# A change to a kernel

A Trainium2 kernel in raw Bass. Each change is traced through the code before it is run; then its result is given, and at the end why.

## The inputs

From the reference program:

~~~python
D_MODEL = 1024
BATCH = 1
SEQ = 1024
DEPTH = 1
DEC_BATCH = 8
DEC_SEQ = 4
PAST_LEN = 1024
PAGE_SIZE = 128
HEAD_DIM = 64
NSA_HEADS = 8
NSA_GROUPS = 2
NSA_HPG = NSA_HEADS // NSA_GROUPS
RET_HEADS = 4
RET_DK = 64
RET_DV = 64
MEM_HEADS = 4
N_MEM = 256
CMP_BLK = 32
CMP_STRIDE = 16
CMP_HID = 256
SLC_BLK = 64
N_SEL = 16
WINDOW = 512
Q_BLK = 128
RET_CHUNK = 128
N_EXPERTS = 32
TOP_K = 4
D_FF = 1024
SWIGLU_LIMIT = 7.0
SWIGLU_ALPHA = 1.702
MOE_BLK = 128
EPS = 1e-6
NEG = -1e30
BIG = 1e9
ROPE_BASE = 10000.0
SLC_RATIO = SLC_BLK // CMP_STRIDE
CMP_OVL = CMP_BLK // CMP_STRIDE - 1
NSA_Q_COLS = NSA_HEADS * HEAD_DIM
NSA_KV_COLS = 2 * NSA_GROUPS * HEAD_DIM
NSA_GATE_COLS = 3 * NSA_HEADS
RET_QK_COLS = RET_HEADS * RET_DK
RET_V_COLS = RET_HEADS * RET_DV
MEM_Q_COLS = MEM_HEADS * HEAD_DIM
SPLIT_SIZES = (NSA_Q_COLS, NSA_KV_COLS, NSA_KV_COLS, NSA_KV_COLS, NSA_GATE_COLS,
               RET_QK_COLS, RET_QK_COLS, RET_V_COLS, RET_V_COLS, MEM_Q_COLS)
~~~

The reference program's inputs, by name, type and shape:

~~~text
x_prompt: float32 [1, 1024, 1024]
x_sample: float32 [8, 4, 1024]
mem_prompt: float32 [1, 256, 1024]
cache_cmp_kv: float32 [1, 80, 128, 2, 2, 64]
cache_slc_kv: float32 [1, 80, 128, 2, 2, 64]
cache_win_kv: float32 [1, 8, 512, 2, 2, 64]
state_ret: float32 [1, 8, 4, 64, 64]
cache_mem_kv: float32 [1, 8, 256, 2, 4, 64]
page_table: int32 [8, 8]
norm1_g: float32 [1, 1024]
w_in: float32 [1, 1024, 2584]
q_norm_g: float32 [1, 64]
k_norm_cmp_g: float32 [1, 64]
k_norm_slc_g: float32 [1, 64]
k_norm_win_g: float32 [1, 64]
cmp_pe_k: float32 [1, 32, 64]
cmp_w1_k: float32 [1, 2048, 256]
cmp_w2_k: float32 [1, 256, 64]
cmp_pe_v: float32 [1, 32, 64]
cmp_w1_v: float32 [1, 2048, 256]
cmp_w2_v: float32 [1, 256, 64]
ret_norm_g: float32 [1, 64]
mem_norm_g: float32 [1, 1024]
w_mem_kv: float32 [1, 1024, 512]
mem_q_norm_g: float32 [1, 64]
mem_k_norm_g: float32 [1, 64]
w_out: float32 [1, 1024, 1024]
norm2_g: float32 [1, 1024]
w_router: float32 [1, 1024, 32]
b_router: float32 [1, 32]
w_up: float32 [1, 32, 1024, 2048]
b_up: float32 [1, 32, 2048]
w_down: float32 [1, 32, 1024, 1024]
b_down: float32 [1, 32, 1024]
~~~

## The kernel

This version passes the check below. Parts that the changes do not touch are left out, as marked.

~~~python
import concourse.bass as bass
from concourse import mybir
from contextlib import ExitStack
ALU = mybir.AluOpType
ACT = mybir.ActivationFunctionType
AX = mybir.AxisListType
F32 = mybir.dt.float32
BF16 = mybir.dt.bfloat16
I32 = mybir.dt.int32
P = 128
D = 1024
KC = D // P
S = 1024
PT = S // P
DB, QS = 8, 4
SR = DB * QS
T = S + SR
NT = PT + 1
HD = 64
G, HPG = 2, 4
NMEM = 256
MT = NMEM // P
IN = 2584
CQ, CKC, CKS, CKW, CGT, CRQ, CRK, CRV, CRG, CMQ = 0, 512, 768, 1024, 1280, 1304, 1560, 1816, 2072, 2328
EPS = 1e-6
NEG = -1e30
NCMP = 63
HID = 256
PAGES, PAGE = 8, 128
POOL_PAGES = (1, 4, 7)
ACT_PAGES = (2, 5)
# ... lines 32 to 43 left out
def shape_tables():
# ... lines 45 to 84 left out
    ds = np.zeros((P, 4, SR))
# ... lines 86 to 112 left out
    early = ("ident", "cos", "sin", "dmaskT", "xi", "zeta", "decay", "quarter", "part", "expert", "blk")
# ... lines 114 to 127 left out
class Ctx:
    pass
def rows(t):
# ... lines 131 to 139 stand in the diff
    pg = lambda t: 4 * min(t, NT) + max(t - NT, 0)
    with ExitStack() as ctx:
# ... lines 142 to 148 stand in the diff
        xnT = [sb(f"xnT{j}", [P, KC, P]) for j in range(2)]
        nrm = sb("nrm", [P, D])
        tr = sb("rotary_t", [P, 2, 512])
        rot, kz = k.rot, k.kz
        z = [sb(f"z{j}", [P, IN]) for j in range(2)]
# ... lines 154 to 162 left out
        zp = [ps(f"zp{j}", [P, 512]) for j in range(2)]
# ... lines 164 to 167 left out
        s_w = [sem(f"w_in_loaded{n}") for n in range(len(SL) + 1)]
        s_x = sem("x_loaded")
        s_xss, s_xms, s_xrt, s_xs = sem("x_squares_summed"), sem("x_mean_square"), sem("x_root"), sem("xs_ready")
        s_xT, s_xnT = sem("xT_done"), sem("xnT_ready")
        s_zmm, s_zev = sem("z_done"), sem("z_evicted")
        s_hsq, s_hms, s_hrt, s_nrm, s_rot = sem("head_squares"), sem("head_mean_square"), sem("head_root"), sem("nrm_ready"), sem("rot_ready")
        s_pt, s_ptev = sem("post_transposed"), sem("post_evicted")
        s_sT, s_sTm, s_o, s_R = sem("ret_scores"), sem("ret_scores_masked"), sem("ret_out"), sem("ret_state_updated")
        s_pool = sem("z_parts_copied")
        s_row = sem("even_heads_done")
        s_out = [sem(f"z_stored{j}") for j in range(2)]
# ... lines 179 to 183 left out
        stored = lambda t: 16 * sum(nout(u) for u in range(t % 2, t + 1, 2))
# ... lines 185 to 187 left out
        def _(sp):
# ... lines 189 to 192 left out
            wv = i["w_in"][0].rearrange("(c p) n -> p c n", p=P)
            def load_w(n):
                c0, cn = SL[n]
# ... lines 196 to 211 left out
            sp.dma_start(k.pages[:], i["page_table"].rearrange("(o b) p -> o (b p)", o=1)).then_inc(s_c, 16)
            for n in range(3, len(SL)):
                load_w(n)
            for t in range(NA):
# ... lines 216 to 221 left out
                if t == NT - 1:
                    sp.wait_ge(s_zmm, zs(NT - 1) + 1)
# ... lines 224 to 229 stand in the diff
                flat = lambda a: a.rearrange("l b s k g d -> (l b s) (k g d)")
                if t < PT:
                    sp.dma_start(flat(o["cmp_p"])[t * P:(t + 1) * P], zz[:, CKC:CKC + 256]).then_inc(so, 16)
                    sp.dma_start(flat(o["slc_p"])[t * P:(t + 1) * P], zz[:, CKS:CKS + 256]).then_inc(so, 16)
                    if t >= 4:
                        sp.dma_start(flat(o["win_p"])[(t - 4) * P:(t - 3) * P], zz[:, CKW:CKW + 256]).then_inc(so, 16)
                elif t == PT:
                    sp.dma_start(flat(o["cmp_s"]), zz[:R, CKC:CKC + 256]).then_inc(so, 16)
                    sp.dma_start(flat(o["slc_s"]), zz[:R, CKS:CKS + 256]).then_inc(so, 16)
                    ws = o["win_s"].rearrange("l b s k g d -> (l b) s (k g d)")
# ... lines 240 to 245 stand in the diff
        @block.gpsimd
        def _(pool):
            for t in range(NA):
                R, zz = rows(t), z[t % 2]
                pool.wait_ge(s_zev, zs(t + 1))
                if t < NT:
                    nc.gpsimd.tensor_copy(k.vs[:R, t, :], zz[:R, CKS + 128:CKS + 256])
                    nc.gpsimd.tensor_copy(k.vw[:R, t, :], zz[:R, CKW + 128:CKW + 256])
                    nc.gpsimd.tensor_copy(k.rg[:R, t, :], zz[:R, CRG:CRG + 256])
                    if t == PT:
                        nc.gpsimd.tensor_copy(k.rvs[:], zz[:R, CRV:CRV + 256])
# ... lines 257 to 262 stand in the diff
            def pre(t):
                R = rows(t)
                pe.wait_ge(s_xs, t + 1)
                if t >= 1:
                    pe.wait_ge(s_xnT, 2 * t)
                for c in range(KC):
                    mm = nc.tensor.transpose(xT[c // 4][:, c % 4, :R], xs[:R, c * P:(c + 1) * P], ident[:R, :R])
                mm.then_inc(s_xT, 1)
            def project(t):
                R = rows(t)
                pe.wait_ge(s_xnT, 2 * t + 2)
                for n, (c0, cn) in enumerate(slices(t)):
                    s = zs(t) + n
                    if t == 0:
                        pe.wait_ge(s_w[n], 16)
                    if t == NT and n == 0:
                        pe.wait_ge(s_w[len(SL)], 16)
                    if s >= 2:
                        pe.wait_ge(s_zev, s - 1)
                    ww = w if t < NT else wm
                    for c in range(KC):
                        mm = nc.tensor.matmul(zp[s % 2][:R, :cn], xnT[t % 2][:, c, :R], ww[:, c, c0:c0 + cn],
                                              start=(c == 0), stop=(c == KC - 1))
                    mm.then_inc(s_zmm, 1)
                    for step in steps(t, n):
                        if step == 1 and t + 1 < NA:
# ... lines 289 to 294 stand in the diff
                if g >= 2:
                    pe.wait_ge(s_ptev, g - 1)
                for m, src in enumerate(srcs):
                    mm = nc.tensor.transpose(pt[g % 2][:, m, :R], src, ident[:R, :R])
                mm.then_inc(s_pt, 1)
            def post(t, step):
                R, zz = rows(t), z[t % 2]
                if step == 2:
                    pe.wait_ge(s_nrm, t + 1)
                    if t >= NT:
                        turn(t, 0, [zz[:, 0:128], zz[:, 128:256]])
                        return
                    turn(t, 0, [nrm[:R, c * P:(c + 1) * P] for c in range(4)])
                    turn(t, 1, [zz[:R, CKS:CKS + 128], zz[:R, CKW:CKW + 128], nrm[:R, 768:896], nrm[:R, 896:1024]])
                if t >= NT:
                    return
                if step == 3:
                    pe.wait_ge(s_rot, t + 1)
                    turn(t, 2, [rot[:R, 0:128], rot[:R, 128:256], qxi[:R, 0:128], qxi[:R, 128:256]])
                    turn(t, 3, [rot[:R, 256:384], rot[:R, 384:512]])
                if t < PT and step == 4:
                    retention_scores(t)
                if t < PT and step == 5:
                    retention_out(t)
            def retention_scores(t):
                pe.wait_ge(s_ptev, pg(t) + 4)
# ... lines 321 to 328 left out
            def retention_out(t):
                zz = z[t % 2]
# ... lines 331 to 337 left out
                for h in range(4):
                    b = 64 * (h % 2)
                    v = zz[:, CRV + h * 64:CRV + h * 64 + 64]
                    mm = nc.tensor.matmul(oR[b:b + 64, 256 + 64 * (h // 2):320 + 64 * (h // 2)], kz[:, h * 64:h * 64 + 64], v,
                                          start=True, stop=True)
                mm.then_inc(s_o, 1)
# ... lines 344 to 350 stand in the diff
            def pre(t):
                R = rows(t)
                act.wait_ge(s_x, 16 * (t + 1))
                if t >= 1:
                    act.wait_ge(s_xT, t)
                nc.scalar.activation(xs[:R, :], xb[:R, :], ACT.Square, accum_out=xss[:R, t:t + 1]).then_inc(s_xss, 1)
                act.wait_ge(s_xms, t + 1)
                nc.scalar.activation(xss[:R, 2 * NA + t:2 * NA + t + 1], xss[:R, NA + t:NA + t + 1], ACT.Sqrt).then_inc(s_xrt, 1)
            def evict_z(t):
                R, zz = rows(t), z[t % 2]
                for n, (c0, cn) in enumerate(slices(t)):
                    s = zs(t) + n
                    act.wait_ge(s_zmm, s + 1)
                    if n == 0 and t >= 2:
                        act.wait_ge(s_out[t % 2], stored(t - 2))
                        act.wait_ge(s_pool, t - 1)
                        if t - 2 < PT:
                            act.wait_ge(s_o, t - 1)
                        else:
                            act.wait_ge(s_pt, pg(t - 1))
                            act.wait_ge(s_rot, min(t - 1, NT))
                    nc.scalar.copy(zz[:R, c0:c0 + cn], zp[s % 2][:R, :cn]).then_inc(s_zev, 1)
                    if n == 0 and t + 1 < NA:
                        pre(t + 1)
# ... lines 375 to 380 stand in the diff
                if t >= 1:
                    act.wait_ge(s_pt, pg(t - 1) + (2 if t - 1 < NT else 1))
                if t < NT:
                    nc.scalar.activation(nrm[:R, 0:512], zz[:R, CQ:CQ + 512], ACT.Square)
                    nc.scalar.activation(nrm[:R, 512:640], zz[:R, CKS:CKS + 128], ACT.Square)
                    nc.scalar.activation(nrm[:R, 640:768], zz[:R, CKW:CKW + 128], ACT.Square)
                    nc.scalar.activation(nrm[:R, 768:1024], zz[:R, CMQ:CMQ + 256], ACT.Square).then_inc(s_hsq, 1)
                else:
                    nc.scalar.activation(nrm[:, 0:256], zz[:, 0:256], ACT.Square).then_inc(s_hsq, 1)
                act.wait_ge(s_hms, t + 1)
                nc.scalar.activation(hss[:R, 1, :], hss[:R, 0, :], ACT.Sqrt).then_inc(s_hrt, 1)
            def evict_post(t, step):
                R = rows(t)
                tk = slice(t * P, t * P + R)
                g = pg(t)
                if step == 2:
                    act.wait_ge(s_pt, g + 1)
                    if t >= NT:
                        nc.scalar.copy(k.mkT[:, :, (t - NT) * P:(t - NT + 1) * P], pt[g % 2][:, 0:2, :]).then_inc(s_ptev, 1)
                        return
                    nc.scalar.activation(k.qT[:, :, tk], pt[g % 2][:, :, :R], ACT.Copy, scale=gq[:, 0:1]).then_inc(s_ptev, 1)
                    act.wait_ge(s_pt, g + 2)
                    q = pt[(g + 1) % 2]
                    nc.scalar.copy(k.ksT[:, tk], q[:, 0, :R])
                    nc.scalar.copy(k.kwT[:, tk], q[:, 1, :R])
                    nc.scalar.activation(k.mqT[:, :, tk], q[:, 2:4, :R], ACT.Copy, scale=gq[:, 1:2]).then_inc(s_ptev, 1)
                if step == 3 and t < NT:
                    act.wait_ge(s_pt, g + 3)
                    nc.scalar.copy(k.rT[:, 0:4, :R], pt[g % 2][:, :, :R]).then_inc(s_ptev, 1)
                    act.wait_ge(s_pt, g + 4)
                    nc.scalar.copy(k.rT[:, 4:6, :R], pt[(g + 1) % 2][:, 0:2, :R]).then_inc(s_ptev, 1)
            act.wait_ge(s_one, 1)
            nc.scalar.activation(xss[:, 2 * NA:2 * NA + 1], hss[:, 0, 0:1], ACT.Sqrt)
            pre(0)
            for t in range(NA):
                if t == 1:
# ... lines 417 to 423 stand in the diff
        def _(dve):
            n_dc = [0]
            def link(ins):
                n_dc[0] += 1
                ins.then_inc(s_dc, 1)
                dve.wait_ge(s_dc, n_dc[0])
            def pre(t):
                R = rows(t)
                dve.wait_ge(s_xss, t + 1)
                nc.vector.tensor_scalar(xss[:R, NA + t:NA + t + 1], xss[:R, t:t + 1], 1.0 / D, EPS, ALU.mult, ALU.add).then_inc(s_xms, 1)
                dve.wait_ge(s_xrt, t + 1)
                link(nc.vector.reciprocal(xss[:R, 3 * NA + t:3 * NA + t + 1], xss[:R, 2 * NA + t:2 * NA + t + 1]))
                nc.vector.tensor_scalar(xs[:R, :], xb[:R, :], xss[:R, 3 * NA + t:3 * NA + t + 1], None, ALU.mult).then_inc(s_xs, 1)
                dve.wait_ge(s_xT, t + 1)
                if t >= 2:
                    dve.wait_ge(s_zmm, zs(t - 1))
                for h in range(2):
                    nc.vector.tensor_tensor(xnT[t % 2][:, 4 * h:4 * h + 4, :R], xT[h][:, :, :R],
                                            bc(gx[:, 0 if t < NT else 1, 4 * h:4 * h + 4], R), ALU.mult).then_inc(s_xnT, 1)
            def norm(t):
                R, zz = rows(t), z[t % 2]
# ... lines 445 to 472 left out
                src = zz[:R, CRQ:CRQ + 512].rearrange("p (h x) -> p h x", x=32)
# ... lines 474 to 485 left out
            def retention(t):
                dve.wait_ge(s_sT, t + 1)
                nc.vector.tensor_tensor(sTm, sTp[:], C[:, at["dmaskT"]].rearrange("p (h n) -> p h n", h=4), ALU.mult).then_inc(s_sTm, 1)
                dve.wait_ge(s_o, t + 1)
                nc.vector.tensor_copy(k.oret[:, t, :], oR[:, 0:256])
                for pair in range(2):
                    for a in range(2):
                        own = slice(64 * a, 64 * a + 64)
                        state = Rbd[pair][own, own]
                        ins = nc.vector.scalar_tensor_tensor(out=state, in0=state, scalar=C[own, at["decay"]][:, pair:pair + 1],
                                                             in1=oR[own, 256 + 64 * pair:320 + 64 * pair], op0=ALU.mult, op1=ALU.add)
                ins.then_inc(s_R, 1)
# ... lines 498 to 502 left out
            for t in range(NA):
# ... lines 504 to 508 left out
                if t + 1 < NA:
                    pre(t + 1)
                if 1 <= t <= PT:
                    retention(t - 1)
# ... lines 513 to 519 stand in the diff
    with ExitStack() as ctx:
# ... lines 521 to 535 stand in the diff
        sTm = of_k[:SR, 1536 + NT * 256:1536 + NT * 256 + 4 * SR].rearrange("p (h n) -> p h n", h=4)
        vz = of_v[:SR, 1024:3072].rearrange("p (h b d) -> p h b d", h=4, b=DB)
        st = of_v[:, 3072:4096].rearrange("p (i b d) -> p i b d", i=2, b=DB)
# ... lines 539 to 541 left out
        dram_state = lambda ap: ap[0].rearrange("b (i a) d e -> (a d) i b e", a=2)
        raw, sq, rt = sb("kc_raw", [P, 252]), sb("kc_sq", [P, 252]), sb("kc_rt", [P, 252])
        tp = [ps(f"ctp{j}", [P, 4, P]) for j in range(3)]
# ... lines 545 to 553 stand in the diff
        s_m, s_g = sem("hidden_done"), sem("gelu_done")
        s_k, s_v = sem("kc_done"), sem("vc_done")
        s_raw, s_sq, s_mean, s_ms, s_rt, s_kc, s_vc = (sem("kc_raw_copied"), sem("kc_squared"), sem("kc_mean_done"),
            sem("kc_mean_square"), sem("kc_root"), sem("kc_ready"), sem("vc_ready"))
        s_dc = sem("cmp_dve_chain")
        s_l, s_z, s_q, s_rs, s_rm, s_ro, s_rd = (sem("state_loaded"), sem("qxi_zeroed"), sem("qxi_spread"), sem("s_ret_scores"),
                                                 sem("s_ret_masked"), sem("s_ret_out"), sem("s_ret_delta"))
        s_sg, s_rms, s_rrt, s_st, s_out, s_gt = (sem("silu_sigmoid"), sem("ret_mean_square"), sem("ret_root"), sem("state_updated"),
# ... lines 562 to 566 left out
        for op, gi, kv in SEQ:
            if op == "T":
                first_t[gi, kv] = nt_
                nt_ += SRC[gi][1] * G
            if op == "M":
                first_m[gi, kv] = nm_
                nm_ += 2
        by_phase = lambda ap: ap.rearrange("p (r n) -> p n r", r=8)
        in_order = lambda t: t[:].rearrange("p a b -> p (a b)").rearrange("p (n r) -> p n r", r=8)
# ... lines 576 to 604 stand in the diff
            sp.wait_ge(s_st, 1)
# ... lines 606 to 623 stand in the diff
                nb = SRC[gi][1]
                if op == "T":
                    for m in range(nT(gi)):
                        n = first_t[gi, kv] + m
                        if n % 2 == 1:
# ... lines 629 to 631 left out
                            if gi == 1 and kv == 1:
                                act.wait_ge(s_out, 32)
                            if gi >= 1:
# ... lines 635 to 645 stand in the diff
                    if gi >= 1:
                        act.wait_ge((s_k, s_v)[kv], gi)
                    for hh in range(2):
                        n = first_m[gi, kv] + hh
                        act.wait_ge(s_m, n + 1)
                        nc.scalar.activation(hid[:, kv, hh, :nb * 126], acc[n % 2][:, :nb * 126], ACT.Gelu_apprx_tanh,
                                             bias=bias[:, 2 * kv + hh:2 * kv + hh + 1]).then_inc(s_g, 1)
                if op == "N":
# ... lines 654 to 658 left out
                    if gi == 1:
                        act.wait_ge(s_rms, 2)
                        nc.scalar.activation(ms[:, 0:4 * PT], ms[:, 0:4 * PT], ACT.Sqrt)
                        nc.scalar.activation(ms[:SR, 4 * PT:], ms[:SR, 4 * PT:], ACT.Sqrt).then_inc(s_rrt, 1)
        @block.tensor
# ... lines 664 to 670 stand in the diff
                    pe.wait_ge(s_te[e], done_by(3, e))
                for h in range(4):
# ... lines 673 to 675 left out
                    for r in range(DB):
                        mm = nc.tensor.matmul(out, qx[b:b + 64, h // 2, r, :], st[b:b + 64, h // 2, r, :], start=False, stop=(r == DB - 1))
# ... lines 678 to 683 left out
            for h in range(4):
                b = 64 * (h % 2)
                mm = nc.tensor.matmul(ret_s[h % 2][:, h // 2, :], k.rT[b:b + 64, 4 + h // 2, :SR], k.rT[b:b + 64, h // 2, :SR],
                                      start=True, stop=True)
            mm.then_inc(s_rs, 1)
            for op, gi, kv in SEQ:
                b0, nb = SRC[gi]
                if op == "T":
# ... lines 692 to 698 stand in the diff
                    for m in range(nT(gi)):
                        n = first_t[gi, kv] + m
                        if n >= 3:
# ... lines 702 to 719 stand in the diff
                        pe.wait_ge(s_te[e], done_by(n_t, e))
                    for hh in range(2):
                        n = first_m[gi, kv] + hh
                        if n >= 2:
                            pe.wait_ge(s_g, n - 1)
# ... lines 725 to 731 stand in the diff
                            for part in range(2):
                                mm = nc.tensor.matmul(bp[:, HID * kv + part:HID * kv + part + 1], sq_r[:, part * P:part * P + P], share[:],
# ... lines 734 to 737 left out
                if op == "S":
                    pe.wait_ge(s_g, first_m[gi, kv] + 2)
                    if gi == 0 and kv == 0:
                        pe.wait_ge(s_s, 16 * 3)
# ... lines 742 to 765 left out
        def _(dve):
            n_dc = [0]
            def link(ins):
                n_dc[0] += 1
                ins.then_inc(s_dc, 1)
                dve.wait_ge(s_dc, n_dc[0])
            parts = ((P, slice(0, PT), 0, 4 * PT), (SR, slice(PT, NT), 4 * PT, 4 * NT))
            def sample_operands():
# ... lines 774 to 780 stand in the diff
                last.then_inc(s_q, 1)
                dve.wait_ge(s_rs, 1)
                dm = B[:SR, at["dmaskTs"]].rearrange("p (i a n) -> p a i n", a=2, i=2)
# ... lines 784 to 786 left out
            def turned(gi, kv):
                for m in range(nT(gi)):
                    n = first_t[gi, kv] + m
                    if n % 2 == 0:
                        dve.wait_ge(s_t, n + 1)
                        if gi == 1 and kv == 1:
                            dve.wait_ge(s_out, 32)
                        if gi >= 1:
                            dve.wait_ge(s_m, first_m[gi - 1, kv] + 2)
                        nc.vector.tensor_copy(by_phase(xT[kv][:, m // G, m % G, :]), in_order(tp[n % 3])).then_inc(s_te[0], 1)
# ... lines 797 to 829 left out
            for op, gi, kv in SEQ:
                b0, nb = SRC[gi]
# ... lines 832 to 862 left out
def phase_prompt(nc, k):
    i, o, at, C, B = k.i, k.o, k.at, k.C, k.B
# ... lines 865 to 893 left out
    NPT, LAG = 4, 2
# ... lines 895 to 899 left out
    with ExitStack() as ctx:
        sb = lambda n, s, d=F32: ctx.enter_context(nc.sbuf_tensor(n, s, d))
        ps = lambda n, s, d=F32: ctx.enter_context(nc.psum_tensor(n, s, d))
        sem = k.sem
# ... lines 904 to 920 left out
        s_pv, s_o = sem("value_step_done"), sem("attn_out_copied")
        s_dc, s_out, s_z = sem("prompt_dve_chain"), sem("ret_state_stored"), sem("zero_ready")
# ... lines 923 to 945 left out
        def _(pe):
            ident = C[:, at["ident"]]
            def scores(x):
# ... lines 949 to 959 left out
                elif kind == "M":
                    for h in range(4):
                        b = 64 * (h % 2)
                        c0 = 512 * (h % 2) + 256 * (h // 2)
# ... lines 964 to 991 left out
            def turn(y):
# ... lines 993 to 1004 left out
                else:
                    p = pbuf(qt, c)
                    for n, (j, kt) in enumerate(part):
                        for g in range(G):
                            c0 = base(kind) + j * P
                            mm = nc.tensor.transpose(out[:, (2 * n + g) * P:(2 * n + g + 1) * P], p[:, g, c0:c0 + P], ident)
                mm.then_inc(s_t, 1)
            def values(y):
# ... lines 1013 to 1015 left out
                src = PTs[y % NPT]
# ... lines 1017 to 1059 left out
        def _(act):
            def exponentials(x):
# ... lines 1062 to 1069 left out
                if kind == "M":
                    if qt:
                        act.wait_ge(s_t, last_step[("M", qt - 1, 0)] + 1)
                    for h in range(4):
                        c0 = 512 * (h % 2) + 256 * (h // 2)
                        ins = nc.scalar.activation(Pm[:, h, :], t[:, c0:c0 + 256], ACT.Exp, bias=nm[:, r, h:h + 1],
# ... lines 1076 to 1082 left out
                for g in range(G):
                    if wide(x) and g:
                        act.wait_ge(s_nm, ex_by[x])
                    src = sc[g][:, 0:w] if wide(x) else t[:, 512 * g:512 * g + w]
                    ins = nc.scalar.activation(pbuf(qt, c)[:, g, b:b + w], src, ACT.Exp, bias=nm[:, r, g:g + 1],
# ... lines 1088 to 1099 left out
            for t in range(NT):
                act.wait_ge(s_rt, t + 1)
                src = op[t % 2][:, 0:2 * P].rearrange("p (m x) -> p m x", m=2)[:, :, :rows(t)]
# ... lines 1103 to 1175 left out
            nc.vector.tensor_copy(identb[:], C[:, at["ident"]])
# ... lines 1177 to 1201 left out
        for pg in range(PAGES):
# ... lines 1203 to 1212 left out
    wv = k.i["w_out"][0]
    c0 = slice(half * 512, half * 512 + 512)
# ... lines 1215 to 1219 left out
def phase_sample(nc, k):
    i, o, at, C, B = k.i, k.o, k.at, k.C, k.B
    NB = DB // 2
    SL, NS, WN, NW, CM = 0, 1024, 1056, 1568, 1600
# ... lines 1224 to 1226 left out
    with ExitStack() as ctx:
        sb = lambda n, s, d=F32: ctx.enter_context(nc.sbuf_tensor(n, s, d))
        ps = lambda n, s, d=F32: ctx.enter_context(nc.psum_tensor(n, s, d))
        sem = k.sem
# ... lines 1231 to 1247 left out
        tp = [ps(f"stp{j}", [P, 4, P]) for j in range(3)]
# ... lines 1249 to 1268 left out
        sp_pages = [pg for pg in range(PAGES) if pg not in POOL_PAGES]
# ... lines 1270 to 1578 left out
def phase_out(nc, k):
    i, at, C, B = k.i, k.at, k.C, k.B
    with ExitStack() as ctx:
        sb = lambda n, s, d=F32: ctx.enter_context(nc.sbuf_tensor(n, s, d))
        ps = lambda n, s, d=F32: ctx.enter_context(nc.psum_tensor(n, s, d))
        sem = k.sem
# ... lines 1585 to 1588 left out
        x2 = [k.nat[:].rearrange("p b s x -> p (b s x)")[:, 4096 + D * j:4096 + D * j + D] for j in range(2)]
# ... lines 1590 to 1605 left out
        tp = [ps(f"etp{j}", [P, 4, P]) for j in range(2)]
        rp, rk = ps("erp", [P, NE]), ps("rankp", [P, NE])
        s_w, s_g, s_x = k.s_w_out, sem("e_small_loaded"), [sem(f"xr_loaded{j}") for j in range(2)]
        s_o, s_x2, s_ss, s_ms, s_rt, s_h = (sem("e_projected"), sem("x2_ready"), sem("e_squares"), sem("e_mean_square"),
                                            sem("e_root"), sem("h_ready"))
        s_t, s_te, s_r, s_l = sem("h_transposed"), sem("e_hT_ready"), sem("e_routed"), sem("logits_ready")
# ... lines 1612 to 1675 left out
                        mm = nc.tensor.transpose(tp[j][:, m, :R], h[t % 2][:R, c * P:c * P + P], C[:R, at["ident"]][:, :R])
# ... lines 1677 to 1689 left out
                nc.tensor.matmul(rk[:R, :], B[:, at["before"]][:, :R], M[:, t, :], start=False, stop=True).then_inc(s_rk, 1)
# ... lines 1691 to 1704 left out
                        mm = nc.tensor.transpose(tp[m // 4][:, m % 4, :], braw[:, m, :], C[:, at["ident"]])
# ... lines 1706 to 1849 left out
def phase_experts(nc, k):
    i, at, C = k.i, k.at, k.C
    with ExitStack() as ctx:
        sb = lambda n, s, d=F32: ctx.enter_context(nc.sbuf_tensor(n, s, d))
        ps = lambda n, s, d=F32: ctx.enter_context(nc.psum_tensor(n, s, d))
        sem = k.sem
# ... lines 1856 to 1866 left out
        ones, nb, inc, st = sb("ones_e", [P, NE]), sb("nb", [P, NE]), sb("inc", [P, NE]), sb("start", [P, NE])
# ... lines 1868 to 1883 left out
        s_l, s_nat, s_st = [sem(f"summed_loaded{t}") for t in range(NT)], [sem(f"rows_in_order_{n}") for n in ("dve", "act")], sem("outputs_stored")
# ... lines 1885 to 1891 left out
        stored = lambda ap: ap.rearrange("p (b c j) -> p c b j", b=4, c=KC)
# ... lines 1893 to 1896 left out
        def need(eng, semaphore, value, absorb=False):
# ... lines 1898 to 2012 left out
        def _(act):
# ... lines 2014 to 2048 left out
            for m, t in enumerate(ORDER):
                R = rows(t)
                dst = k.o["xp"][0, t * P:t * P + P, :] if t < PT else k.o["xs"].rearrange("b s d -> (b s) d")
# ... lines 2052 to 2057 left out
        def _(dve):
# ... lines 2059 to 2121 left out
            def columns_of(n_is, mine, rows_in, columns, everywhere, index):
                for w in range(2):
                    ins = V.transpose(columns[:, w, :], rows_in[:, :, w])
                ins.then_inc(s_is, 1)
                need(dve, s_is, n_is + 1, absorb=mine)
                for q in range(4):
                    ins = V.tensor_copy(everywhere[32 * q:32 * q + 32], columns[:])
# ... lines 2129 to 2135 left out
            for h in range(2):
                for w in range(2):
                    ins = V.transpose(turned[:, h, w, :], got[:, h, :, w])
# ... lines 2139 to 2166 left out
def program(nc, i, o, at):
    k = Ctx()
    k.i, k.o = i, o
    with ExitStack() as ctx:
        taken = []
        def sem(name):
            taken.append(nc.alloc_semaphore(name))
            return taken[-1]
# ... lines 2175 to 2178 left out
        k.sem = sem
# ... lines 2180 to 2183 left out
        sb = lambda n, s, d=F32: ctx.enter_context(nc.sbuf_tensor(n, s, d))
# ... lines 2185 to 2189 left out
        k.early = sb("w_up0", [P, 2, KC, 512])
        with ExitStack() as att:
# ... lines 2192 to 2203 left out
            k.kz = sb("kz", [P, 256])
            k.rvs = sb("rvs", [SR, 256])
# ... lines 2206 to 2216 stand in the diff
                k.nat = dec.enter_context(nc.sbuf_tensor("cache_rows", [P, DB // 2, PAGES, 256], F32))
                k.natw = dec.enter_context(nc.sbuf_tensor("window_rows", [P, DB // 2, 4, 256], F32))
                k.s_u0 = sem("first_up_piece_loaded")
                k.s_cache, k.s_cache_pool = sem("caches_loaded"), sem("pool_caches_loaded")
                k.s_keys, k.s_vals = [sem(f"keys_loaded{b}") for b in range(DB // 2)], [sem(f"values_loaded{b}") for b in range(DB // 2)]
                k.s_keys_pool, k.s_vals_pool = [sem(f"pool_keys_loaded{b}") for b in range(DB // 2)], [sem(f"pool_values_loaded{b}") for b in range(DB // 2)]
                k.w_out = [t[:, 0:4096].rearrange("p (c n) -> p c n", c=KC) for t in (rg_oret[:], k.nat[:].rearrange("p b s x -> p (b s x)"))]
# ... lines 2224 to 2243 left out
    (tables_a, tables_b), at, tokens, slots = shape_tables()
# ... lines 2245 to 2252 left out
    for n, shape in _OUTS:
# ... lines 2254 to 2257 left out
~~~

## The check

Each version is built for the chip and then run in the instruction-level simulator with its race detector on. The run must end, and the outputs must be finite and agree with the reference within bounds. A version can fail by a data race, a semaphore race, a deadlock, NaN or inf, wrong values, a read of memory that it has not written, or a refusal by the build. The simulator fills memory that was never written with NaN and refuses most reads of bytes that still belong to an earlier tile.

## Change 1, to the kernel above

~~~diff
--- before.py
+++ after.py
@@ -131,9 +131,27 @@
     return SR if t == PT else P
 def bc(ap, n):
     return ap.unsqueeze(2).broadcast_to([ap.shape[0], ap.shape[1], n])
+SRC = [(8, 1), (0, 4), (4, 4)]
+SP_PAGES = [pg for pg in range(PAGES) if pg not in POOL_PAGES + ACT_PAGES]
+def load_pages(k, eng, gi, sequences, pages, semaphore):
+    for b in sequences:
+        for pg in pages:
+            n = (SRC[gi][0] + b) * PAGES + pg
+            page = eng.value_load(k.pages[0:1, n:n + 1], min_val=0, max_val=k.i["cache_cmp_kv"].shape[1] - 1)
+            src = k.i["cache_cmp_kv"][0, bass.ds(page, 1)].rearrange("o (m r) k g d -> (o m) r (k g) d", r=2)
+            h = 64 * (pg % 2)
+            dst = k.x2[b][h:h + 64, pg // 2].rearrange("p a (r d) -> p r a d", r=2)
+            for r in range(2):
+                eng.dma_start(dst[:, r], src[:, r]).then_inc(semaphore[gi], 16)
+def load_prompt(k, eng, r, semaphore):
+    prompt = k.o["cmp_p"].rearrange("l b (t m r) k g d -> (l b m) t r (k g) d", m=P, r=2)
+    rows_of = k.hid.rearrange("p (t a x) -> p t a x", t=4, a=4)
+    for jt in range(4):
+        eng.dma_start(rows_of[:, jt].rearrange("p a (r d) -> p r a d", r=2)[:, r], prompt[:, jt, r]).then_inc(semaphore[0], 16)
 def phase_project(nc, k):
     i, o, at, C = k.i, k.o, k.at, k.C
     NA = NT + MT
+    REST = (IN - 2048) // 4
     SL = [(n * 512, min(512, IN - n * 512)) for n in range(6)]
     slices = lambda t: SL if t < NT else [(0, 512)]
     zs = lambda t: 6 * min(t, NT) + max(t - NT, 0)
@@ -142,7 +160,7 @@
         sb = lambda n, s, d=F32: ctx.enter_context(nc.sbuf_tensor(n, s, d))
         ps = lambda n, s, d=F32: ctx.enter_context(nc.psum_tensor(n, s, d))
         sem = k.sem
-        w = sb("w_in", [P, KC, IN])
+        w = k.w_in
         wm = w[:, :, 0:512]
         xb = sb("x", [P, D])
         xs = sb("xs", [P, D])
@@ -224,6 +242,14 @@
                     sp.dma_start(wm, i["w_mem_kv"][0].rearrange("(c p) n -> p c n", p=P)).then_inc(s_w[len(SL)], 16)
                 if t + 2 < NA:
                     load_x(t + 2)
+                if t == PT:
+                    for j in range(2):
+                        sp.wait_ge(s_out[j], stored(PT - 2 + j))
+                    sp.wait_ge(s_zmm, zs(NT))
+                    load_prompt(k, sp, 0, k.s_pairs)
+                    wk = i["cmp_w1_k"][0].rearrange("(c p) h -> p c h", p=P)
+                    sp.dma_start(k.key_w[0], wk[:, 0:8]).then_inc(k.s_key_w, 16)
+                    sp.dma_start(k.key_w[1], wk[:, 8:13]).then_inc(k.s_key_w, 16)
                 sp.wait_ge(s_nrm, t + 1)
                 zz, R = z[t % 2], rows(t)
                 so = s_out[t % 2]
@@ -240,6 +266,8 @@
                     sp.dma_start(ws[:, WIN - QS:, :], zz[:R, CKW:CKW + 256]).then_inc(so, 16)
                 else:
                     sp.dma_start(flat(o["mem_p"])[(t - NT) * P:(t - NT + 1) * P], zz[:, 0:512]).then_inc(so, 16)
+                if t >= PT:
+                    load_pages(k, sp, 1, ((0,), (1,), (2, 3))[t - PT], SP_PAGES, k.s_pairs)
             for j in range(2):
                 last = NA - 1 if (NA - 1) % 2 == j else NA - 2
                 sp.wait_ge(s_out[j], stored(last))
@@ -257,6 +285,13 @@
                     nc.gpsimd.tensor_copy(k.gate[:R, t, :], zz[:R, CGT:CGT + 24]).then_inc(s_pool, 1)
                 else:
                     nc.gpsimd.tensor_copy(k.mv[:, t - NT, :], zz[:, 256:512]).then_inc(s_pool, 1)
+                if t == PT:
+                    for j in range(2):
+                        pool.wait_ge(s_out[j], stored(PT - 2 + j))
+                    pool.wait_ge(s_zmm, zs(NT))
+                    load_prompt(k, pool, 1, k.s_pool_pairs)
+                if t >= PT:
+                    load_pages(k, pool, 1, ((0,), (1,), (2, 3))[t - PT], POOL_PAGES, k.s_pool_pairs)
         @block.tensor
         def _(pe):
             ident = C[:, at["ident"]]
@@ -289,6 +324,26 @@
                             pre(t + 1)
                         if step >= 2 and t >= 1:
                             post(t - 1, step)
+            def project_sample():
+                t = PT
+                pe.wait_ge(s_xnT, 2 * t + 2)
+                pe.wait_ge(s_zev, zs(t) - 1)
+                for c in range(KC):
+                    for n in range(4):
+                        mm = nc.tensor.matmul(zp[0][32 * n:32 * n + 32, :], xnT[t % 2][:, c, :SR], w[:, c, 512 * n:512 * n + 512],
+                                              start=(c == 0), stop=(c == KC - 1))
+                mm.then_inc(s_zmm, 4)
+                pre(t + 1)
+                post(t - 1, 2)
+                pe.wait_ge(s_zev, zs(t))
+                for c in range(KC):
+                    for n in range(4):
+                        c0 = 2048 + REST * n
+                        mm = nc.tensor.matmul(zp[1][32 * n:32 * n + 32, :REST], xnT[t % 2][:, c, :SR], w[:, c, c0:c0 + REST],
+                                              start=(c == 0), stop=(c == KC - 1))
+                mm.then_inc(s_zmm, 2)
+                for step in (3, 4, 5):
+                    post(t - 1, step)
             def turn(t, j, srcs):
                 g = pg(t) + j
                 R = rows(t)
@@ -344,7 +399,10 @@
             pe.wait_ge(s_c0, 32)
             pre(0)
             for t in range(NA):
-                project(t)
+                if t == PT:
+                    project_sample()
+                else:
+                    project(t)
             post(NA - 1, 2)
         @block.scalar
         def _(act):
@@ -375,6 +433,23 @@
                     for step in steps(t, n):
                         if t >= 1:
                             evict_post(t - 1, step)
+            def evict_sample():
+                t, zz = PT, z[PT % 2]
+                act.wait_ge(s_zmm, zs(t) + 4)
+                act.wait_ge(s_out[t % 2], stored(t - 2))
+                act.wait_ge(s_pool, t - 1)
+                act.wait_ge(s_o, t - 1)
+                for n in range(4):
+                    nc.scalar.copy(zz[:SR, 512 * n:512 * n + 512], zp[0][32 * n:32 * n + 32, :]).then_inc(s_zev, 1)
+                    if n == 0:
+                        pre(t + 1)
+                evict_post(t - 1, 2)
+                act.wait_ge(s_zmm, zs(t) + 6)
+                for n in range(4):
+                    c0 = 2048 + REST * n
+                    ins = nc.scalar.copy(zz[:SR, c0:c0 + REST], zp[1][32 * n:32 * n + 32, :REST])
+                ins.then_inc(s_zev, 2)
+                evict_post(t - 1, 3)
             def squares(t):
                 R, zz = rows(t), z[t % 2]
                 act.wait_ge(s_zev, zs(t + 1))
@@ -417,7 +492,10 @@
                     act.wait_ge(s_g0, 1)
                 if t >= 1:
                     squares(t - 1)
-                evict_z(t)
+                if t == PT:
+                    evict_sample()
+                else:
+                    evict_z(t)
             squares(NA - 1)
             evict_post(NA - 1, 2)
         @block.vector
@@ -513,7 +591,6 @@
             norm(NA - 1)
 def phase_compress(nc, k):
     i, o, at, C, B = k.i, k.o, k.at, k.C, k.B
-    SRC = [(8, 1), (0, 4), (4, 4)]
     SEQ = [("T", 0, 0), ("T", 0, 1), ("M", 0, 0), ("T", 1, 0), ("S", 0, 0), ("M", 0, 1), ("N", 0, 0), ("T", 1, 1),
            ("S", 0, 1), ("M", 1, 0), ("T", 2, 0), ("S", 1, 0), ("M", 1, 1), ("N", 1, 0), ("T", 2, 1), ("S", 1, 1),
            ("M", 2, 0), ("S", 2, 0), ("M", 2, 1), ("N", 2, 0), ("S", 2, 1)]
@@ -521,15 +598,15 @@
         sb = lambda n, s, d=F32: ctx.enter_context(nc.sbuf_tensor(n, s, d))
         ps = lambda n, s, d=F32: ctx.enter_context(nc.psum_tensor(n, s, d))
         sem = k.sem
-        x2 = sb("x2", [P, 4, 4, 4, P])
         xT = [sb(f"x2T{j}", [P, 4, G, 512]) for j in range(2)]
-        w1 = [sb(f"w1{j}", [P, 16, HID]) for j in range(2)]
+        rest_w = sb("weight_rest", [P, 7, HID])
+        w1 = [[k.key_w[0][:, jj] for jj in range(8)] + [k.key_w[1][:, jj] for jj in range(5)] + [rest_w[:, jj] for jj in range(3)],
+              [k.value_w[jj % 2][:, jj // 2] for jj in range(12)] + [rest_w[:, 3 + jj] for jj in range(4)]]
         w2 = sb("w2", [P, 2, 2, HD])
         pe_c, gkc = k.pe_c, k.gkc
         bias = sb("cbias", [P, 4])
-        hid_all = sb("hid", [P, 4 * 4 * P])
-        hid = hid_all[:, 0:2 * 2 * 504].rearrange("p (a b n) -> p a b n", a=2, b=2)
-        x2_of = [hid_all[:].rearrange("p (e t a x) -> p e t a x", e=1, t=4, a=4), x2, x2]
+        hid = k.hid[:, 0:2 * 2 * 504].rearrange("p (a b n) -> p a b n", a=2, b=2)
+        x2_of = [[k.hid.rearrange("p (t a x) -> p t a x", t=4, a=4)], k.x2, k.x2]
         of_v = xT[1][:].rearrange("p b g n -> p (b g n)")
         of_k = xT[0][:].rearrange("p b g n -> p (b g n)")
         qx = of_k[:, 1024 + NT * 256:1536 + NT * 256].rearrange("p (i b n) -> p i b n", i=2, b=DB)
@@ -545,9 +622,8 @@
         acc = [ps(f"cacc{j}", [P, 512]) for j in range(2)]
         ret_o = [t[:SR, 0, :].rearrange("p (i n) -> p i n", i=2) for t in tp[1:]]
         kcp, vcp, bp = ps("kcp", [P, 512]), ps("vcp", [P, 512]), ps("cbp", [P, 512])
-        s_w = [sem(f"cmp_w_loaded{j}") for j in range(2)]
-        s_s, s_x = sem("cmp_small_loaded"), [sem(f"pairs_loaded{j}") for j in range(3)]
-        s_xo = [sem(f"pool_pairs_loaded{j}") for j in range(3)]
+        s_w = [k.s_key_w, sem("value_weights_loaded")]
+        s_s, s_x, s_xo = sem("cmp_small_loaded"), k.s_pairs, k.s_pool_pairs
         s_xa = [None] + [sem(f"act_pairs_loaded{j}") for j in range(2)]
         s_t, s_te = sem("pairs_transposed"), [sem("pairs_evicted_dve"), sem("pairs_evicted_act")]
         s_b, s_be = sem("pe_bias_done"), sem("pe_bias_evicted")
@@ -576,29 +652,11 @@
         nT = lambda gi: SRC[gi][1] * G
         done_by = lambda n, e: (n + 1 - e) // 2
         block = ctx.enter_context(nc.Block())
-        def load_pages(eng, gi, pages, semaphore):
-            b0, nb = SRC[gi]
-            for b in range(nb):
-                for pg in pages:
-                    n = (b0 + b) * PAGES + pg
-                    page = eng.value_load(k.pages[0:1, n:n + 1], min_val=0, max_val=i["cache_cmp_kv"].shape[1] - 1)
-                    src = i["cache_cmp_kv"][0, bass.ds(page, 1)].rearrange("o (m r) k g d -> (o m) r (k g) d", r=2)
-                    h = 64 * (pg % 2)
-                    dst = x2[h:h + 64, b, pg // 2].rearrange("p a (r d) -> p r a d", r=2)
-                    for r in range(2):
-                        eng.dma_start(dst[:, r], src[:, r]).then_inc(semaphore[gi], 16)
-        def load_prompt(eng, r, semaphore):
-            prompt = o["cmp_p"].rearrange("l b (t m r) k g d -> (l b m) t r (k g) d", m=P, r=2)
-            for jt in range(4):
-                eng.dma_start(x2_of[0][:, 0, jt].rearrange("p a (r d) -> p r a d", r=2)[:, r], prompt[:, jt, r]).then_inc(semaphore[0], 16)
-        sp_pages = [pg for pg in range(PAGES) if pg not in POOL_PAGES + ACT_PAGES]
         @block.sync
         def _(sp):
-            load_prompt(sp, 0, s_x)
             for m in range(2):
                 sp.dma_start(st[:, m], dram_state(i["state_ret"])[:, m]).then_inc(s_l, 16)
-            sp.dma_start(B[:], i["tables_b"]).then_inc(s_l, 16)
-            load_pages(sp, 1, sp_pages, s_x)
+            sp.dma_start(B, i["tables_b"]).then_inc(k.s_tables_b, 16)
             for j, n in enumerate(("k", "v")):
                 sp.dma_start(w2[:, j], i[f"cmp_w2_{n}"][0].rearrange("(c p) d -> p c d", p=P)).then_inc(s_s, 16)
             sp.dma_start(gain[:], i["ret_norm_g"].broadcast_to([P, HD])).then_inc(s_s, 16)
@@ -606,18 +664,16 @@
             for m in range(2):
                 sp.dma_start(dram_state(o["ret_s"])[:, m], st[:, m]).then_inc(s_out, 16)
             sp.wait_ge(s_t, first_t[1, 1] + nT(1))
-            load_pages(sp, 2, sp_pages, s_x)
+            load_pages(k, sp, 2, range(4), SP_PAGES, s_x)
             sp.wait_ge(s_out, 32)
         @block.gpsimd
         def _(pool):
             nc.gpsimd.memset(qx[:], 0.0).then_inc(s_z, 1)
-            load_prompt(pool, 1, s_xo)
-            load_pages(pool, 1, POOL_PAGES, s_xo)
             pool.wait_ge(s_t, first_t[1, 1] + nT(1))
-            load_pages(pool, 2, POOL_PAGES, s_xo)
+            load_pages(k, pool, 2, range(4), POOL_PAGES, s_xo)
         @block.scalar
         def _(act):
-            act.dma_start(w1[0][:], i["cmp_w1_k"][0].rearrange("(c p) h -> p c h", p=P)).then_inc(s_w[0], 16)
+            act.dma_start(rest_w[:, 0:3], i["cmp_w1_k"][0].rearrange("(c p) h -> p c h", p=P)[:, 13:16]).then_inc(s_w[0], 16)
             for R, ts in ((P, slice(0, PT)), (SR, slice(PT, NT))):
                 nc.scalar.activation(silu[:R, ts], k.rg[:R, ts], ACT.Sigmoid).then_inc(s_sg, 1)
             for op, gi, kv in SEQ:
@@ -635,11 +691,14 @@
                                 act.wait_ge(s_m, first_m[gi - 1, kv] + 2)
                             nc.scalar.copy(by_phase(xT[kv][:, m // G, m % G, :]), in_order(tp[n % 3])).then_inc(s_te[1], 1)
                 if (op, gi, kv) == ("T", 0, 1):
-                    load_pages(act, 1, ACT_PAGES, s_xa)
-                    act.dma_start(w1[1][:], i["cmp_w1_v"][0].rearrange("(c p) h -> p c h", p=P)).then_inc(s_w[1], 16)
+                    load_pages(k, act, 1, range(4), ACT_PAGES, s_xa)
+                    wv = i["cmp_w1_v"][0].rearrange("(c p) h -> p c h", p=P)
+                    for e in range(2):
+                        act.dma_start(k.value_w[e], wv[:, e:12:2]).then_inc(s_w[1], 16)
+                    act.dma_start(rest_w[:, 3:7], wv[:, 12:16]).then_inc(s_w[1], 16)
                 if (op, gi, kv) == ("T", 1, 1):
                     act.wait_ge(s_t, first_t[1, 1] + nT(1))
-                    load_pages(act, 2, ACT_PAGES, s_xa)
+                    load_pages(k, act, 2, range(4), ACT_PAGES, s_xa)
                 if op == "M":
                     if gi == 0:
                         act.wait_ge(s_be, kv + 1)
@@ -664,7 +723,8 @@
         def _(pe):
             ident = C[:, at["ident"]]
             def retention():
-                pe.wait_ge(s_l, 48)
+                pe.wait_ge(s_l, 32)
+                pe.wait_ge(k.s_tables_b, 16)
                 pe.wait_ge(s_q, 1)
                 pe.wait_ge(s_rm, 1)
                 for e in range(2):
@@ -692,7 +752,7 @@
                     if (gi, kv) == (1, 0):
                         pe.wait_ge(s_rc, 1)
                     if kv == 0:
-                        pe.wait_ge(s_x[gi], 16 * (2 * nb * len(sp_pages) if gi else 4))
+                        pe.wait_ge(s_x[gi], 16 * (2 * nb * len(SP_PAGES) if gi else 4))
                         pe.wait_ge(s_xo[gi], 16 * (2 * nb * len(POOL_PAGES) if gi else 4))
                         if gi:
                             pe.wait_ge(s_xa[gi], 16 * 2 * nb * len(ACT_PAGES))
@@ -702,18 +762,18 @@
                             for e in range(2):
                                 pe.wait_ge(s_te[e], done_by(n - 2, e))
                         for jt in range(4):
-                            mm = nc.tensor.transpose(tp[n % 3][:, jt, :], x2_of[gi][:, m // G, jt, kv * G + m % G, :], ident)
+                            mm = nc.tensor.transpose(tp[n % 3][:, jt, :], x2_of[gi][m // G][:, jt, kv * G + m % G, :], ident)
                         mm.then_inc(s_t, 1)
                 if op == "M":
                     if gi == 0:
-                        pe.wait_ge(s_w[kv], 16)
+                        pe.wait_ge(s_w[kv], 16 * 3)
                         pe.wait_ge(k.s_enc, 64)
                         if kv:
                             pe.wait_ge(s_be, 1)
                         for jj in range(16):
                             q = 32 * (jj % 4)
                             mm = nc.tensor.matmul(bp[q:q + 32, HID * kv:HID * kv + HID], pe_c[:, kv, jj:jj + 1].broadcast_to([P, 32]),
-                                                  w1[kv][:, jj, :], start=jj < 4, stop=jj >= 12)
+                                                  w1[kv][jj], start=jj < 4, stop=jj >= 12)
                         mm.then_inc(s_b, 1)
                     n_t = first_t[gi, kv] + nT(gi)
                     for e in range(2):
@@ -725,7 +785,7 @@
                         for jj in range(16):
                             rhs = xT[kv][:, :nb].rearrange("p b g m -> p (b g) m")[:, :, 64 * (jj % 8) + jj // 8:64 * (jj % 8) + jj // 8 + NCMP]
                             mm = nc.tensor.matmul(acc[n % 2][:, :nb * 126].rearrange("p (b n) -> p b n", n=NCMP),
-                                                  w1[kv][:, jj, hh * P:hh * P + P], rhs, start=(jj == 0), stop=(jj == 15))
+                                                  w1[kv][jj][:, hh * P:hh * P + P], rhs, start=(jj == 0), stop=(jj == 15))
                         mm.then_inc(s_m, 1)
                         if gi == 0 and hh == 0:
                             pe.wait_ge(s_bp, kv + 1)
@@ -774,7 +834,8 @@
                 dve.wait_ge(s_z, 1)
                 for r in range(DB):
                     nc.vector.tensor_copy(qx[:, :, r, r * QS:(r + 1) * QS], k.rT[:, 2:4, r * QS:(r + 1) * QS])
-                dve.wait_ge(s_l, 48)
+                dve.wait_ge(s_l, 32)
+                dve.wait_ge(k.s_tables_b, 16)
                 for h in range(4):
                     last = nc.vector.tensor_tensor(vz[:, h], k.rvs[:, h * 64:h * 64 + 64].unsqueeze(1).broadcast_to([SR, DB, HD]),
                                                    bc(B[:SR, at["ofrow"]], HD), ALU.mult)
@@ -2206,11 +2267,26 @@
             k.pages = sb("pages", [1, DB * PAGES], I32)
             k.Rbd = [sb("ret_state0", [P, P])[:], shared[:, 8064:8192]]
             k.pe_c, k.gkc, k.s_enc = k.key[:].rearrange("p (j c) -> p j c", j=2), k.cnt[:, 0:1], sem("encodings_loaded")
-            phase_project(nc, k)
-            k.B = sb("tables_b_sb", [P, i["tables_b"].shape[1]])
-            k.kcT = sb("kcT", [P, DB + 1, NCMP])
-            k.vc = sb("vc", [NCMP, DB + 1, P])
-            phase_compress(nc, k)
+            k.s_pairs = [sem(f"pairs_loaded{j}") for j in range(3)]
+            k.s_pool_pairs = [sem(f"pool_pairs_loaded{j}") for j in range(3)]
+            k.s_key_w, k.s_tables_b = sem("key_weights_loaded"), sem("tables_b_loaded")
+            nB, nk, nv = i["tables_b"].shape[1], (DB + 1) * NCMP, (DB + 1) * P
+            def kept(home):
+                k.B = home[:, 0:nB]
+                k.kcT = home[:, nB:nB + nk].rearrange("p (b n) -> p b n", n=NCMP)
+                k.vc = home[:NCMP, nB + nk:nB + nk + nv].rearrange("p (b x) -> p b x", x=P)
+            with ExitStack() as early:
+                k.w_in = early.enter_context(nc.sbuf_tensor("w_in", [P, KC, IN], F32))
+                strip = lambda c: k.w_in[:, c, 512:2560]
+                by_row = lambda ap: ap.rearrange("p (c h) -> p c h", h=HID)
+                k.hid = strip(2)
+                k.x2 = [strip(3 + b).rearrange("p (t a x) -> p t a x", t=4, a=4) for b in range(4)]
+                k.key_w = [by_row(strip(7)), by_row(k.w_in[:, 1, 1280:2560])]
+                k.value_w = [k.w_in[:, 2:8, 256 * e:256 * e + 256] for e in range(2)]
+                kept(k.w_in[:].rearrange("p c n -> p (c n)"))
+                phase_project(nc, k)
+                phase_compress(nc, k)
+            sb("kept_part_of_w_in", [P, nB + nk + nv])
             k.mixT = sb("mixT", [P, KC, T])
             recycle()
             with ExitStack() as dec:
~~~

### Trace

1. The hunks, in order.
   - `SRC`, `SP_PAGES`, `load_pages` and `load_prompt` become module level. They target `k.x2[b]`, `k.hid`, `k.pages` and `semaphore[gi]`.
   - `w = k.w_in`. SP at `t == PT` waits `s_out` and `s_zmm`, then loads the prompt rows and two key weight pieces. SP and Pool load pages at t = 8, 9, 10.
   - `project_sample` and `evict_sample` use column tiles in `zp[0]` and `zp[1]`, with `s_zmm` +4/+2 and `s_zev` 4×1/+2.
   - Compress gets `rest_w`, a list-valued `w1`, aliased `hid`/`x2`, `s_l` 48→32 with `s_tables_b`, and weight waits of 48.
   - `program` carves strips of `w_in`, puts `B`, `kcT` and `vc` at its start, and later reserves `kept_part_of_w_in`.

2. Strip geometry, in floats of a row of 8×2584. `hid` is c=2, 512:2560. `x2` is c=3..6, same columns. `key_w[0]` is c=7, 8×256=2048. `key_w[1]` is c=1, 1280:2560, 5×256. `value_w` is c=2..7, columns 0:512. These are disjoint. The kept part is flat 0 to nB+567+1152, and `key_w[1]` starts at 2584+1280=3864, so they are disjoint while nB ≤ 2145. The width of `tables_b` is in lines left out; nothing printed contradicts the bound.

3. Do the early loads overwrite weights still in use? Tiles 9 and 10 use `wm`, columns 0:512 only. Early destinations all start at column 512 or above. Reads of those columns end with tile 8, and both SP and Pool wait `s_zmm >= zs(NT)` = 54. Tile 8 goes 48→52→54, with 54 on the last matmul. The Trainium skill's tensor page says matmuls complete in program order, so 54 covers them all. Closed.

4. The `wm` load waits `zs(8)+1` = 49. The first increment passing it gives 52, after all matmuls over columns 0:2048, which include 0:512. The second batch reads from 2048. No overlap.

5. Column tiles: `zp[0][32 * n:32 * n + 32, :]`, n=0..3, M=32, K=128, N=512 is one 2 KiB bank. REST=(2584-2048)/4=134, so n=3 covers 2450:2584. Four groups are open in one bank, each with `start=(c == 0)`. Does one clear another's bits? By the Trainium skill's PSUM page, the clear is per bank × 32-partition quadrant, and each group owns one quadrant. Start partitions 0/32/64/96 are column tile positions; the bias matmul into `bp[q:q+32]` uses the same form. The ACT copies read quadrant n and write partitions 0:32 with equal counts of 32, fp32.

6. PSUM slots. Slice 46 used `zp[0]`; `s_zev >= 47` covers it. Slice 47 used `zp[1]`; `>= 48` covers it. Tile 9: s=54, waits 53, a value skipped, met at 54, which is after both batches' copies. Tile 10: s=55, waits 54. Pool and squares for tile 8 wait 54. Totals agree: 48+4+2.

7. Deadlock at tile 8? PE batch one needs `s_xnT` 18 and `s_zev` 47. ACT waits 52, from batch one, and `s_out[0]` stored(6), `s_pool` 7 and `s_o` 7, from earlier iterations. It copies n=0 and runs `pre(9)`, letting DVE and PE finish pre(9). PE `post(7,2)` turns g=28, 29 waiting `s_ptev` 27, 28. ACT evicts them, then waits 54; batch two needs only `s_zev` 48. Then g=30, 31 wait 29, 30. `retention_scores(7)` needs 32 from `evict_post(7,3)`. `retention_out` follows the mask multiply of DVE `retention(7)`, after `pre(9)`. The chain closes without a cycle.

8. SP now blocks at t=8 until 54. Does anything before 54 need SP later? x for tile 9 was loaded in iteration 7, and stores of 6 and 7 are issued. No. Pool has already done its tile 8 copies and incremented `s_pool` before blocking.

9. xnT reuse: DVE `pre(10)` waits `zs(9)` = 54 before writing `xnT[0]`, which tile 8 reads. Held.

10. Prompt rows are read back from `cmp_p` in DRAM. Are all eight tiles stored? SP waits `s_out[0] >= stored(6)` and `s_out[1] >= stored(7)`, cumulative sums over even and odd tiles. Pool waits the same. Could tile 8 increments meet Pool's wait early? SP issues those only after its own waits, so the earlier DMAs have landed. Closed.

11. `value_load` of `k.pages` moves into this block. Its DMA increments `s_c`; no printed line waits `s_c`, since those lines are left out. SP and Pool wait for 54, which needs `post(7,2)`, hence `s_nrm` 8 from DVE. Other users of `s_c` likely wait its total, so the chain plausibly reaches the pages; the deciding wait is unseen.

12. Page counts. `SP_PAGES` = 0, 3, 6. Sequences (0), (1), (2,3) make four: 4×3×2×16=384, matching `16 * (2 * nb * len(SP_PAGES))`. Pool likewise 384, ACT 4×2×2×16=256. Prompt: 4×16 each. Group 2 loads keep the `s_t` wait against transposes reading `x2`.

13. Weights. Key: 8 + 5 + 3 blocks, three DMAs, wait 48. Value: `wv[:, e:12:2]` has six blocks for e=0 and 1; block jj=2m+e is read as `value_w[jj % 2][:, jj // 2]`, correct, e.g. jj=11 is e=1, m=5. Blocks 12..15 sit in `rest_w` 3..6. Value loads start in compress, after the projection block, so `wm` reads are over.

14. `B`'s DMA is likewise in compress. Both printed consumers wait `s_l` 32 and `s_tables_b` 16. `k.s_enc` already spans both phases, so semaphores allocated beside it survive.

15. Space in compress: growth is 82688+7168−(32768+32768+8192+6876)−4nB = 9252−4nB bytes. Beyond `w_in`, compress's printed buffers come to about 44,000 bytes, against projection's 45,248; the total cannot be formed. After `early` closes, `kept_part_of_w_in` is the next reservation, where `w_in` began, with size nB+1719, so `mixT` lands after `kcT` and `vc`. This rests on stack placement. `hid` views use 2016 of 2048 floats.

16. Weighing: no certain fault appears. The riskiest new access is the early DMA into `w_in` strips during projection, closed by `wait_ge(s_zmm, zs(NT))`. Residual doubt lies in the width of `tables_b`, the pages wait, the larger compute increments and the reserved region. The forecast is a pass.

Verdict before the run: it passes the check (chance of passing: 79 in 100).

### Result

The version passed the check. It also gave the right result on a Trainium2 chip.

## Why change 1 passed

A near version read memory that it had not written, or went out of bounds:

~~~text
RuntimeError: Attempt to read data for sbuf tensor tables_b_keys (id: 48) accessed memory that's potentially conflicting with
  - w_in (line 2279, 
~~~

From that version to this one:

~~~diff
--- before.py
+++ after.py
@@ -2287,5 +2287,5 @@
                 phase_project(nc, k)
                 phase_compress(nc, k)
-            kept(sb("tables_b_keys", [P, nB + nk + nv])[:])
+            sb("kept_part_of_w_in", [P, nB + nk + nv])
             k.mixT = sb("mixT", [P, KC, T])
             recycle()
~~~

The fragile place is the end of the `early` block. `kept` lays `k.B`, `k.kcT` and `k.vc` over the first nB + 567 + 1152 floats of `w_in`, compress fills them through that name, and later phases still read them after `w_in` is released. Two things keep this right. The views stay those of `kept(k.w_in[:].rearrange("p c n -> p (c n)"))`, and `sb("kept_part_of_w_in", [P, nB + nk + nv])` only reserves the region, so that `mixT` and later buffers land beyond it. The reservation itself is never read or written.

The near version instead ran `kept(sb("tables_b_keys", [P, nB + nk + nv])[:])` at that point. That rebinds the three views to a new tensor that nothing had written. Its message names a read of `tables_b_keys` meeting bytes that conflict with `w_in`, which fits: the bytes were written under the old name. Which instruction read first is not printed; likely it was one in a later phase. The deciding rule is the check's own, shown by the message: for most reads, bytes must be read through the tensor that wrote them. What the near version would do on a chip is not run.

During projection, `wait_ge(s_zmm, zs(NT))` (54) holds the early DMAs until tile 8's last matmul is done.

The trace in hindsight. Step 15 comes nearest to the deciding point: the reservation keeps `mixT` off `kcT` and `vc`. It admits resting on stack placement, and it does not say why the views must keep the name `w_in`, which is the near version's fault. Step 3 closes the main projection risk with 54.

4×3×2×16 = 384, 3864 − 1719 = 2145, and 82688 + 7168 − 80604 = 9252 bytes before 4nB all hold.

Step 2 left the width of `tables_b` open, step 11 inferred the wait for `k.pages` from left-out lines, and step 15 could not total the space. The pass settles the fit, and in the runs made the pages were read correctly and the larger increments were accepted.

To carry over. When views of a released buffer must outlive it, check that every later read still goes through the tensor that wrote the bytes, and that the new allocation at that place only reserves the space.
